# A change to a kernel

A Trainium2 kernel in raw Bass. Each change is traced through the code before it is run; then its result is given, and at the end why.

## The inputs

From the reference program:

~~~python
D_MODEL = 1024
BATCH = 1
SEQ = 256
DEPTH = 2
D_MIX = D_MODEL
GROUP_W = D_MIX // 4
ROPE_THETA = 500000.0
NORM_EPS = 1e-6
Q_BLOCK = 128
NEG = -1e30
FORCE = 1e4
F32 = jnp.float32
MLA_HEADS = 4
MLA_NOPE = 64
MLA_ROPE = 32
MLA_V = GROUP_W // MLA_HEADS
MLA_Q_RANK = 192
MLA_KV_RANK = 128
NSA_HEADS = 4
NSA_HD = GROUP_W // NSA_HEADS
NSA_ROT = NSA_HD // 4
CMP_STRIDE = 16
CMP_LEN = 2 * CMP_STRIDE
SEL_LEN = 64
SEL_TOPN = 16
WINDOW = 512
LRU_W = GROUP_W
LRU_BLOCKS = 4
LRU_BW = LRU_W // LRU_BLOCKS
LRU_C = 8.0
CONV_W = 4
SSD_HEADS = 4
SSD_HD = GROUP_W // SSD_HEADS
SSD_GROUPS = 2
SSD_STATE = 128
SSD_CHUNK = 128
SSD_DI = SSD_HEADS * SSD_HD
SSD_XBC = SSD_DI + 2 * SSD_GROUPS * SSD_STATE
MLA_COLS = MLA_Q_RANK + MLA_KV_RANK + MLA_ROPE
NSA_COLS = NSA_HEADS * NSA_HD + 6 * NSA_HD + 3 * NSA_HEADS
LRU_COLS = 2 * LRU_W
SSD_COLS = SSD_DI + SSD_XBC + SSD_HEADS
IN_COLS = MLA_COLS + NSA_COLS + LRU_COLS + SSD_COLS
D_FF = 3584
N_EXPERTS = 8
TOP_K = 2
~~~

The reference program's inputs, by name, type and shape:

~~~text
x: float32 [1, 256, 1024]
positions: int32 [256]
norm_mix: float32 [2, 1024]
w_in: float32 [2, 1024, 2544]
mla_q_norm: float32 [2, 192]
mla_w_uq: float32 [2, 192, 384]
mla_kv_norm: float32 [2, 128]
mla_w_ukv: float32 [2, 128, 512]
nsa_cmp_pe: float32 [2, 2, 32, 64]
nsa_w_cmp: float32 [2, 2, 2048, 64]
lru_conv_w: float32 [2, 4, 256]
lru_conv_b: float32 [2, 256]
lru_w_gate: float32 [2, 2, 4, 64, 64]
lru_b_gate: float32 [2, 2, 256]
lru_lambda: float32 [2, 256]
ssd_conv_w: float32 [2, 4, 768]
ssd_conv_b: float32 [2, 768]
ssd_dt_bias: float32 [2, 4]
ssd_a_log: float32 [2, 4]
ssd_d: float32 [2, 4]
group_norm: float32 [2, 4, 256]
w_out: float32 [2, 1024, 1024]
norm_ffn: float32 [2, 1024]
ffn_w_gate: float32 [1, 1024, 3584]
ffn_w_up: float32 [1, 1024, 3584]
ffn_w_down: float32 [1, 3584, 1024]
moe_router: float32 [1, 1024, 8]
moe_w_gate: float32 [1, 8, 1024, 3584]
moe_w_up: float32 [1, 8, 1024, 3584]
moe_w_down: float32 [1, 8, 3584, 1024]
norm_final: float32 [1024]
~~~

## The kernel

This version passes the check below. Parts that the changes do not touch are left out, as marked.

~~~python
from contextlib import ExitStack
import numpy as np
import concourse.bass as bass
from concourse import mybir
F32 = mybir.dt.float32
F32R = mybir.dt.float32r
I32 = mybir.dt.int32
U32 = mybir.dt.uint32
ALU = mybir.AluOpType
ACT = mybir.ActivationFunctionType
AX = mybir.AxisListType
P = 128
# ... lines 13 to 17 left out
HD, NROT, NH = 64, 16, 4
CSTRIDE, CLEN = 16, 32
SSD_H, SSD_G = 4, 2
GW = 256
RING = 7
# ... lines 23 to 28 stand in the diff
          ssd_dt_bias, ssd_a_log, ssd_d, group_norm, w_out, norm_ffn, ffn_w_gate, ffn_w_up, ffn_w_down,
          moe_router, moe_w_gate, moe_w_up, moe_w_down, norm_final, out):
    D = x.shape[2]
    S = x.shape[1]
    L = norm_mix.shape[0]
    TB = S // P
    KT = D // P
    FF = ffn_w_gate.shape[2]
    NCH = FF // FC
    FT = FC // P
    NE = moe_w_gate.shape[1]
    NC = S // CSTRIDE - 1
    O_NSA = QR + KVR + ROPE
# ... lines 42 to 51 left out
    MIX_SLOTS, FFN_SLOTS = 14, 6 * NCH
    assert MIX_SLOTS % RING == 0 and FFN_SLOTS % RING == 0
    BASE_MIX = [0, MIX_SLOTS + FFN_SLOTS]
    BASE_FFN = [MIX_SLOTS, 2 * MIX_SLOTS + FFN_SLOTS]
    JOBS = NE + 3
    JT = JOBS + 1
    ctx = ExitStack()
    with ctx:
        def sb(name, shape, dt=F32):
            return ctx.enter_context(nc.sbuf_tensor(name, shape, dt))
        def sem(name):
            return ctx.enter_context(nc.semaphore(name))
        ring = sb("ring", [P, RING, SLOT])
        ident = sb("ident", [P, P])
        upper = sb("upper", [P, P])
        strict = sb("strict", [P, P])
        ones = sb("ones", [P, P])
        cbias = sb("cbias", [P, 2 * P])
        cmask = sb("cmask", [P, TB, NC])
        cmbias = sb("cmbias", [P, TB, NC])
        iota = sb("iota", [P, P])
        minus_half = sb("minus_half", [P, 4])
        prow = sb("prow", [P, L, P])
        par = sb("par", [P, L, P])
# ... lines 76 to 79 left out
        pe_t = sb("pe_t", [P, L, CLEN])
        lru_w = sb("lru_w", [P, L, 2, 2, P])
        ssd_par = sb("ssd_par", [P, L, 3, SSD_H])
        neg_a = sb("neg_a", [P, L, SSD_H])
# ... lines 84 to 90 stand in the diff
        inv = sb("inv", [P, 16])
        ang = sb("ang", [P, TB, 16])
        rk = sb("rk", [P, 2, TB, 16])
        rr = sb("rr", [P, 2, TB, 16])
        trig = sb("trig", [P, 2, TB, 16])
        xres = sb("xres", [P, TB, D])
        hn = sb("hn", [P, TB, D])
        hT = sb("hT", [P, KT, S])
        stat = sb("stat", [P, 44])
        rstd = sb("rstd", [P, 44])
        flag = sb("flag", [P, 1])
# ... lines 102 to 188 left out
        xT_hi = parts("xT_hi", KT, P)
        xT_lo = parts("xT_lo", KT, P)
        xg = take(KT, P)
# ... lines 192 to 195 left out
        pick = take(TB, P)
        tokv = take(TB, 3)
        slotv = take(3)
        slot_w = take(1)
        own_row = take(1)
        spare_row = take(1)
# ... lines 202 to 204 left out
        logit = take(TB, NE)
        top = take(TB, 8)
        topf = take(TB, 8)
        topw = take(4, TB)
        hot = take(2, TB, NE)
        sel = take(TB, NE)
        gatew = take(TB, NE)
        rank1 = take(TB, NE)
        rank = take(TB, JT)
        jgate = take(TB, JT)
        cnt = take(NE)
        ovf = take(NE)
        ovpos = take(NE)
        in_job = take(NE)
        prod8 = take(TB, NE)
        steer_f = take(4)
        topi = sb("topi", [P, TB, 8], U32)
        steer = sb("steer", [1, 4], I32)
        row_from = sb("row_from", [P, 1], U32)
        row_to = sb("row_to", [P, 1], U32)
        normed_rows = nc.dram_tensor("normed_rows", [S, D], F32, kind="Internal").ap()
        sum_rows = nc.dram_tensor("sum_rows", [S + P, D], F32, kind="Internal").ap()
        banks = [ctx.enter_context(nc.psum_tensor(f"bank{i}", [P, 512], F32)) for i in range(8)]
        slot_full = [sem(f"slot_full{i}") for i in range(RING)]
        x_in, prow_in, mixw_in, misc_in = sem("x_in"), sem("prow_in"), sem("mixw_in"), sem("misc_in")
        late_in = sem("late_in")
        pos_in, prow_zero, lru_w_zero = sem("pos_in"), sem("prow_zero"), sem("lru_w_zero")
        consts_ready, inv_ready = sem("consts_ready"), sem("inv_ready")
        pool_chain, dve_chain, act_chain = sem("pool_chain"), sem("dve_chain"), sem("act_chain")
# ... lines 234 to 237 left out
        ms_ready, rstd_ready = sem("ms_ready"), sem("rstd_ready")
        hn_ready, proj_done, res_ready = sem("hn_ready"), sem("proj_done"), sem("res_ready")
# ... lines 240 to 247 left out
        hi_ready, lo_ready, units_used = sem("hi_ready"), sem("lo_ready"), sem("units_used")
        hT_hi_ready, hT_lo_ready = sem("hT_hi_ready"), sem("hT_lo_ready")
        silu_done, hid_ready, hidT_done = sem("silu_done"), sem("hid_ready"), sem("hidT_done")
        hidT_hi_ready, hidT_lo_ready = sem("hidT_hi_ready"), sem("hidT_lo_ready")
        route_logits, route_diff, route_exp = sem("route_logits"), sem("route_diff"), sem("route_exp")
        sel_ready, ranks_done, steer_ready = sem("sel_ready"), sem("ranks_done"), sem("steer_ready")
        pick_ready, slotv_done, from_ready = sem("pick_ready"), sem("slotv_done"), sem("from_ready")
        slotv_took, to_part = sem("slotv_took"), sem("to_part")
        to_ready, hn_stored, sums_stored = sem("to_ready"), sem("hn_stored"), sem("sums_stored")
        xg_in, y_added = sem("xg_in"), sem("y_added")
        sums_in = [sem(f"sums_in{tb}") for tb in range(TB)]
        xg_done, xg_ready = sem("xg_done"), sem("xg_ready")
# ... lines 260 to 265 stand in the diff
                           ("scw", 24), ("scb", 6), ("kvn", 1), ("qn", 2)):
            PR[name] = n
# ... lines 268 to 289 left out
        DENSE = NCH * TB
# ... lines 291 to 303 left out
        def _(pe):
# ... lines 305 to 317 left out
            def turn_normed(norm):
                b = [bank(0) for _ in range(4)]
                for tb in range(TB):
                    pe.wait_ge(hn_ready, TB * norm + tb + 1)
                    for g in range(4):
                        for k in range(2):
                            mm = pe.transpose(b[g][:, (2 * k + tb) * P:(2 * k + tb + 1) * P],
                                              hn[:, tb, (2 * g + k) * P:(2 * g + k + 1) * P], ident[:, :])
                        if tb == TB - 1:
                            give(mm, 0)
                            mark["turned", norm, g] = gave[0] - 3 + g
# ... lines 329 to 337 left out
            def products3(o, x_hi, x_lo, w, start, stop, low):
# ... lines 339 to 341 left out
                return pe.matmul(o, x_lo, w, start=False, stop=False)
            def parts_of(u0, base, at, low):
                if low:
                    pe.wait_ge(lo_ready, u0 + (at + 1))
# ... lines 346 to 355 stand in the diff
                            for k in range(4):
                                t = slice(i * P, (i + 1) * P)
                                mm = products3(banks[bank0 + (c * n + i) % 2][:, :], x_hi[:, 4 * h + k, t],
                                               x_lo[:, 4 * h + k, t], w[:, k, :], h == 0 and k == 0,
                                               h == 1 and k == 3, low)
                    mm.then_inc(units_used, 1)
                def down(c, h):
                    if h == 0:
                        pe.wait_ge(hidT_lo_ready, s0 + n * (c + 1))
# ... lines 365 to 411 left out
            for l in range(L):
# ... lines 413 to 677 left out
                def project_output(i):
# ... lines 679 to 684 left out
                    for tb, low in order:
# ... lines 686 to 692 left out
                        if last and low and tb == 0:
                            mm.then_inc(proj_done, 1)
                    mm.then_inc(units_used, 1)
                turn_output(2)
                project_output(0)
                turn_output(0)
# ... lines 699 to 723 stand in the diff
                    mm = pe.matmul(banks[6][:, 0:3], pick[:, tb, :], tokv[:, tb, :], start=(tb == 0),
# ... lines 725 to 731 stand in the diff
                    mm = pe.transpose(banks[6 + d // 4][:, (d % 4) * P:(d % 4 + 1) * P],
                                      xg_tok[:, d * P:(d + 1) * P], ident[:, :])
                mm.then_inc(xg_done, 1)
            def gather(jobs_before):
                pe.wait_ge(slotv_took, jobs_before + 1)
                pe.wait_ge(from_ready, jobs_before + 1)
                for d in range(KT):
                    for tb in range(TB):
                        mm = pe.matmul(banks[6 + d // 4][:, (d % 4) * P:(d % 4 + 1) * P],
                                       hn[:, tb, d * P:(d + 1) * P], pick[:, tb, :], start=(tb == 0),
                                       stop=(tb == TB - 1))
                mm.then_inc(xg_done, 1)
            def combine(tb, b0):
                for half in range(2):
# ... lines 746 to 755 stand in the diff
                            pe.wait_ge(pickT_ready, spilled + 1)
                            combine(0, 6)
                    if c == 1 and spilled is not None:
                        pe.wait_ge(comb_took, spilled * 2 + 1)
                        combine(1, 6)
                    if c == 3:
                        if spilled is not None:
                            pe.wait_ge(comb_took, spilled * 2 + 2)
                        pe.wait_ge(xg_ready, j + 1)
                        slot_values(j + 1)
                    if c == 5:
                        if rows_in_dram(j, spilled):
# ... lines 768 to 777 stand in the diff
            with pe.Fori(0, 3) as o:
                with pe.If(novf_r > o):
                    job(o + NE, o * FFN_SLOTS + (BASE_FFN[1] + NE * FFN_SLOTS), o * NCH + (DENSE + NE * NCH), o)
            pe.wait_ge(y_ready, novf_r * 2 + (2 * NE + 2))
            pe.wait_ge(pickT_ready, novf_r + 1)
            pe.wait_ge(xg_ready, novf_r + (NE + 1))
# ... lines 784 to 786 left out
        def _(sp):
# ... lines 788 to 864 left out
        def _(pool):
            chain = [0]
            def link(ins):
                chain[0] += 1
                ins.then_inc(pool_chain, 1)
                pool.wait_ge(pool_chain, chain[0])
# ... lines 871 to 893 left out
            link(pool.affine_select(out=cbias[:, P:2 * P], in_=cbias[:, P:2 * P], compare_op=ALU.is_ge, fill=NEG,
                                    base=0, pattern=[[-1, P]], channel_multiplier=1))
            for tb in range(TB):
                for m, fill in ((cmask, 0.0), (cmbias, NEG)):
                    link(pool.affine_select(out=m[:, tb, :], in_=m[:, tb, :], compare_op=ALU.is_ge, fill=fill,
                                            base=tb * P - (CLEN - 1), pattern=[[-CSTRIDE, NC]],
# ... lines 900 to 904 left out
            def roots(n, i=0, last=True):
                c0 = 4 * sets[0] + i
# ... lines 907 to 910 left out
                pool.tensor_tensor(rstd[:, c0:c0 + n], stat[:, c0:c0 + n], minus_half[:, 0:n], ALU.pow)\
                    .then_inc(rstd_ready, 1)
            for l in range(L):
                roots(1, 0, False)
                roots(1, 1)
                if l == 0:
# ... lines 917 to 919 left out
                    for odd in range(2):
                        o = odd * 64
                        pool.dma_start(lru_w[o:o + 64, :, :, :, o:o + 64].rearrange("i l g k j -> i (l g k) j"),
                                       lru_w_gate.rearrange("l g (k q) i j -> q i (l g k) j", q=2)[odd])\
# ... lines 924 to 930 stand in the diff
                roots(2)
                roots(4)
# ... lines 933 to 937 left out
            for tb in range(TB):
                pool.wait_ge(hn_ready, TB * (2 * L - 1) + tb + 1)
                pool.dma_start(normed_rows[tb * P:(tb + 1) * P, :], hn[:, tb, :]).then_inc(hn_stored, 16)
            for r0, tb in ((0, 0), (P, 1), (S, 0)):
                pool.dma_start(sum_rows[r0:r0 + P, :], xres[:, tb, :]).then_inc(sums_stored, 16)
            def gather(jobs_before):
                pool.wait_ge(from_ready, jobs_before + 1)
                pool.indirect_dma_start(xg_tok, None, normed_rows,
                                        bass.IndirectOffsetOnAxis(ap=row_from[:, 0:1], axis=0)).then_inc(xg_in, 16)
            def add_rows(jobs_before):
                pool.wait_ge(to_ready, jobs_before + 1)
                pool.wait_ge(y_ready, jobs_before * 2 + 2)
                pool.indirect_dma_start(sum_rows, bass.IndirectOffsetOnAxis(ap=row_to[:, 0:1], axis=0), ysb[:, :],
# ... lines 951 to 957 stand in the diff
                    gather(j + 1)
            pool.wait_ge(y_added, 16 * NE)
            for tb in range(TB):
                pool.dma_start(xres[:, tb, :], sum_rows[tb * P:(tb + 1) * P, :]).then_inc(sums_in[tb], 16)
# ... lines 962 to 964 left out
        def _(act):
            chain = [0]
            took = [0]
            def link(ins):
                chain[0] += 1
                ins.then_inc(act_chain, 1)
                act.wait_ge(act_chain, chain[0])
# ... lines 972 to 984 left out
            fills = [0] * RING
            def split(p, dmas=1, n=512):
                fills[p % RING] += 16 * dmas
                act.wait_ge(slot_full[p % RING], fills[p % RING])
                if p >= SPLIT:
                    act.wait_ge(units_used, p - SPLIT + 1)
                dst = w_hi[:, p % SPLIT, :].rearrange("p (k n) -> p k n", k=4)
                act.activation(dst[:, :, 0:n], slot_k(p)[:, :, 0:n], ACT.Copy).then_inc(hi_ready, 1)
# ... lines 993 to 997 left out
            def ffn(n, base, u0, s0, fill0, filled0, ahead, more=None):
                landed = [0] * RING
                def split(at):
                    i = (base + at) % RING
                    landed[i] += 16
                    if at < ahead:
                        return
                    act.wait_ge(slot_full[i], fill0 + (filled0[i] + landed[i]))
                    act.wait_ge(units_used, u0 + (at - SPLIT + 1))
                    act.activation(w_hi[:, (base + at) % SPLIT, :], ring[:, i, :], ACT.Copy).then_inc(hi_ready, 1)
# ... lines 1008 to 1031 left out
            for l in range(L):
# ... lines 1033 to 1168 left out
                for i, q in enumerate(W_OUT_ORDER):
# ... lines 1170 to 1173 left out
                    else:
                        act.wait_ge(dve_took, mark["yT", l, 2 if q == 3 else q])
                    act.activation(yT_hi[:, 2 * q:2 * q + 2, :], yT[:, 2 * q:2 * q + 2, :], ACT.Copy)\
# ... lines 1177 to 1187 stand in the diff
                    split(p + 16)
                    ffn(TB, BASE_FFN[0], BASE_FFN[0], 0, 0, filled0, 3)
                    fills[:] = [n + 16 * FFN_SLOTS // RING for n in filled0]
            act.wait_ge(route_diff, 1)
            act.activation(topw[:, 1, :], topw[:, 0, :], ACT.Exp).then_inc(route_exp, 1)
            PER_JOB = 16 * FFN_SLOTS // RING
            def weighted_output(u0, jobs_before):
                act.wait_ge(units_used, u0)
                act.wait_ge(to_ready, jobs_before + 1)
                for half in range(2):
                    act.activation(ysb[:, half * 512:(half + 1) * 512], banks[4 + half][:, :], ACT.Copy,
                                   scale=slot_w[:, 0:1]).then_inc(y_ready, 1)
            def plain_output(u0):
                act.wait_ge(units_used, u0)
                for half in range(2):
                    act.activation(ysb[:, half * 512:(half + 1) * 512], banks[4 + half][:, :], ACT.Copy)\
                        .then_inc(y_ready, 1)
            def split_tokens(jobs_before, u_read=None):
                act.wait_ge(xg_ready, jobs_before + 1)
# ... lines 1207 to 1223 stand in the diff
            novf_r = act.value_load(steer[0:1, 3:4], min_val=0, max_val=3)
            with act.Fori(0, 3) as o:
# ... lines 1226 to 1229 left out
        def _(dve):
            chain = [0]
            took = [0]
            def link(ins):
                chain[0] += 1
                ins.then_inc(dve_chain, 1)
                dve.wait_ge(dve_chain, chain[0])
            counts = {}
            def signal(ins, name, s):
                counts[name] = counts.get(name, TB if name == "hn" else 0) + 1
                ins.then_inc(s, 1)
                dve.wait_ge(s, counts[name])
# ... lines 1242 to 1283 left out
            def normed(l2, turn_set):
                for tb in range(TB if l2 else 0):
                    dve.wait_ge(rstd_ready, 7 * (l2 // 2) + 5 * (l2 % 2) + tb + 1)
                    signal(dve.tensor_scalar(hn[:, tb, :], xres[:, tb, :],
                                             rstd[:, 4 * turn_set + tb:4 * turn_set + tb + 1], None, ALU.mult),
                           "hn", hn_ready)
                l, which = divmod(l2, 2)
                c0 = PR["ffn" if which else "mix"]
                for g in range(6):
                    if g < 4:
                        b = filled()
                        gain = par[:, l, c0 + 2 * g:c0 + 2 * g + 2].unsqueeze(2).broadcast_to([P, 2, S])
                        take_bank(dve.tensor_tensor(hT[:, 2 * g:2 * g + 2, :],
                                                    b[:, :].rearrange("p (k t) -> p k t", k=2), gain, ALU.mult))
                    if g >= 2 and l2 < 3:
                        dve.wait_ge(hT_hi_ready, 4 * l2 + g - 1)
                        at = slice(2 * (g - 2), 2 * (g - 1))
                        dve.tensor_tensor(hT_lo[:, at, :], hT[:, at, :], hT_hi[:, at, :].bitcast(F32), ALU.subtract)\
                            .then_inc(hT_lo_ready, 1)
# ... lines 1303 to 1311 left out
            def split(p, n=512):
                dve.wait_ge(hi_ready, p + 1)
                hi = w_hi[:, p % SPLIT, :].bitcast(F32).rearrange("p (k n) -> p k n", k=4)
# ... lines 1315 to 1327 stand in the diff
                    if at < ahead:
                        return
                    dve.wait_ge(hi_ready, u0 + (at + 1))
                    v = (base + at) % SPLIT
                    dve.tensor_tensor(w_lo[:, v, :], ring[:, (base + at) % RING, :], w_hi[:, v, :].bitcast(F32),
                                      ALU.subtract).then_inc(lo_ready, 1)
                def turned(c):
                    for i in range(n):
                        v = (c * n + i) % 2
                        dve.wait_ge(hidT_hi_ready, s0 + (c * n + i + 1))
# ... lines 1338 to 1366 left out
            for l in range(L):
                p = BASE_MIX[l]
                (qtok, kcat, vtok, xb, xbc, qT, kT, nqT, kvcT, ksT, kwT, kcT, vc, nacs, cin, xtok, xdt, dec1,
                 dec0) = mix_bufs[l]
                link(dve.memset(lraw[:, 0:2, 0:3], 0.0))
# ... lines 1372 to 1377 stand in the diff
                split(p + 1)
                if l == 0:
# ... lines 1380 to 1441 left out
                def conv(dst, raw, w, bias_, n, lo, hi):
                    for i in range(lo, hi):
                        link(dve.tensor_scalar(dst[:, i, :], raw[:, i, 0:S], pcol(l, w, i), pcol(l, bias_, i),
                                               ALU.mult, ALU.add))
                        for t in range(1, 4):
                            ins = dve.scalar_tensor_tensor(out=dst[:, i, :], in0=raw[:, i, t:t + S],
# ... lines 1448 to 1469 left out
                for i in range(2):
                    src = kvcT[:, 16 * i:16 * i + 16 * NC].rearrange("p (n j) -> p j n", j=16)
                    pos = pe_t[:, l, 16 * i:16 * i + 16].unsqueeze(2).broadcast_to([P, 16, NC])
                    ins = dve.tensor_tensor(cin[:, 16 * i:16 * i + 16, :], src, pos, ALU.add)
# ... lines 1474 to 1500 left out
                def outputs(n):
# ... lines 1502 to 1513 left out
                    if br in ("win", "cmp"):
                        ins = dve.tensor_tensor(ob[:, tb, :], ob[:, tb, :], ot[:, :], ALU.add)
# ... lines 1516 to 1520 left out
                for n in range(len(AJ) + 2):
# ... lines 1522 to 1596 left out
                    if n == 5:
# ... lines 1598 to 1601 left out
                        for d, w in ((dec0, S), (dec1, P)):
                            b = filled()
                            for g_ in range(SSD_G):
                                v = d[:, 2 * g_:2 * g_ + 2, :]
                                sc = b[:, g_ * w:(g_ + 1) * w].unsqueeze(1).broadcast_to([P, 2, w])
                                ins = dve.tensor_tensor(v, v, sc, ALU.mult)
# ... lines 1608 to 1632 left out
                    if n == 9:
                        dve.wait_ge(lru_act, 5 * l + 5)
                        link(dve.reciprocal(lrstd[:, :], lrstd[:, :]))
                        for i in range(2):
                            ins = dve.scalar_tensor_tensor(out=yT[:, 4 + i, :], in0=lgate[:, i, :],
# ... lines 1638 to 1652 left out
                def turned_output(grp):
                    b = filled()
                    gain = par[:, l, PR["grp"] + 2 * grp:PR["grp"] + 2 * grp + 2].unsqueeze(2)\
# ... lines 1656 to 1679 left out
                turned_output(0)
                turned_output(1)
                split_output(2)
# ... lines 1683 to 1695 stand in the diff
                    ffn(TB, BASE_FFN[0], BASE_FFN[0], 0, 3)
                    dve.wait_ge(proj_done, 2)
                    add_sums(0)
                    dve.wait_ge(units_used, BASE_FFN[0] + FFN_SLOTS)
                    add_sums(1)
            def rows_to(jobs_before):
                dve.wait_ge(y_added, jobs_before * 16)
                dve.wait_ge(slotv_took, jobs_before)
                dve.tensor_copy(slot_w[:, :], slotv[:, 1:2])
                dve.scalar_tensor_tensor(out=spare_part[:, :], in0=slotv[:, 2:3], scalar=-1.0, in1=spare_row[:, :],
# ... lines 1706 to 1749 stand in the diff
                    ins = dve.tensor_scalar(tokv[:, tb, 1:2], ones[:, 0:1], jgate[:, tb, bass.ds(j, 1)], None, ALU.mult)
                ins.then_inc(pick_ready, 1)
            def rows_from(jobs_before):
                dve.wait_ge(slotv_done, jobs_before + 1)
                dve.tensor_copy(slotv[:, :], banks[6][:, 0:3]).then_inc(slotv_took, 1)
                dve.tensor_copy(row_from[:, :], banks[6][:, 0:1]).then_inc(from_ready, 1)
            def gathered(jobs_before):
                dve.wait_ge(xg_done, jobs_before + 1)
                for i in range(2):
                    gain = par[:, 1, PR["ffn"] + 4 * i:PR["ffn"] + 4 * i + 4].unsqueeze(2).broadcast_to([P, 4, P])
                    ins = dve.tensor_tensor(xg[:, 4 * i:4 * i + 4, :],
                                            banks[6 + i][:, :].rearrange("p (d t) -> p d t", d=4), gain, ALU.mult)
                ins.then_inc(xg_ready, 1)
            def split_tokens(jobs_before):
# ... lines 1764 to 1774 stand in the diff
                for src, dst in ((rank1, rank), (gatew, jgate)):
                    link(dve.tensor_tensor(prod8[:, :, :], src[:, :, :], pickj, ALU.mult))
                    link(dve.tensor_reduce(dst[:, :, NE + o:NE + o + 1], prod8[:, :, :], AX.X, ALU.add))
                link(dve.tensor_scalar(rank[:, :, NE + o:NE + o + 1], rank[:, :, NE + o:NE + o + 1], -1.0 - P, None,
# ... lines 1779 to 1788 stand in the diff
                    ins = dve.tensor_scalar(tok_at[:, tb:tb + 1], slotv[:, 0:1], float(-tb * P), None, ALU.add)
                ins.then_inc(tok_at_ready, 1)
# ... lines 1791 to 1795 left out
            def add_combined(tb, b0, blocks_before):
                dve.wait_ge(comb_done, blocks_before + 1)
                for half in range(2):
                    r = xres[:, tb, half * 512:(half + 1) * 512]
# ... lines 1800 to 1806 stand in the diff
                        if rows_in_dram(j, spilled):
                            rows_to(j + 1)
                        elif spilled is None:
                            turned_picks(j + 1, 1)
                        else:
                            turned_picks(j + 1, spilled + 2)
                        picks(j + 1)
                    if c == 3:
# ... lines 1815 to 1824 stand in the diff
            novf_r = dve.value_load(steer[0:1, 3:4], min_val=0, max_val=3)
            with dve.Fori(0, 3) as o:
# ... lines 1827 to 1855 left out
~~~

## The check

Each version is built for the chip and then run in the instruction-level simulator with its race detector on. The run must end, and the outputs must be finite and agree with the reference within bounds. A version can fail by a data race, a semaphore race, a deadlock, NaN or inf, wrong values, a read of memory that it has not written, or a refusal by the build. The simulator fills memory that was never written with NaN and refuses most reads of bytes that still belong to an earlier tile.

## Change 1, to the kernel above

~~~diff
--- before.py
+++ after.py
@@ -23,6 +23,7 @@
 SLOT = 2048
 FC = 512
 SPLIT = 3
+RW = 64
 W_OUT_ORDER = (2, 3, 0, 1)
 def trunk(nc, x, positions, norm_mix, w_in, mla_q_norm, mla_w_uq, mla_kv_norm, mla_w_ukv, nsa_cmp_pe,
           nsa_w_cmp, lru_conv_w, lru_conv_b, lru_w_gate, lru_b_gate, lru_lambda, ssd_conv_w, ssd_conv_b,
@@ -84,7 +85,8 @@
         lru_c = sb("lru_c", [P, L, 4])
         lru_t = sb("lru_t", [P, L, 6, 2])
         half_b = sb("half_b", [P, L, 4])
-        router = sb("router", [P, KT, NE])
+        router = sb("router", [P, RW + (KT - 1) * NE])
+        flag2 = sb("flag2", [P, 1])
         gfin = sb("gfin", [P, D])
         pos_i = sb("pos_i", [P, TB], I32)
         pos_f = sb("pos_f", [P, TB])
@@ -260,6 +262,10 @@
         xT_hi_ready, xT_lo_ready = sem("xT_hi_ready"), sem("xT_lo_ready")
         y_ready, tok_at_ready, pickT_ready = sem("y_ready"), sem("tok_at_ready"), sem("pickT_ready")
         comb_done, comb_took = sem("comb_done"), sem("comb_took")
+        half_added, raw_turned = sem("half_added"), sem("raw_turned")
+        raw_act, raw_dve, router_ready = sem("raw_act"), sem("raw_dve"), sem("router_ready")
+        pick0_ready, xg0_done, xg0_took = sem("pick0_ready"), sem("xg0_done"), sem("xg0_took")
+        x0_hi, x0_lo = sem("x0_hi"), sem("x0_lo")
         out_ready, out_stored = sem("out_ready"), sem("out_stored")
         PR, n = {}, 0
         for name, rows in (("mix", 8), ("ffn", 8), ("grp", 8), ("lcw", 8), ("lcb", 2), ("lbg", 4), ("lam", 2),
@@ -346,10 +352,12 @@
                 else:
                     pe.wait_ge(hi_ready, u0 + (at + 1))
                 return (w_lo if low else w_hi)[:, (base + at) % SPLIT, :]
-            def ffn(n, base, x_hi, x_lo, u0, s0, more=None):
+            def ffn(n, base, x_hi, x_lo, u0, s0, more=None, first=False):
                 def project(bank0, c, h, at):
                     if n == TB and bank0 == 0 and c == 0:
                         pe.wait_ge(hT_lo_ready, 4 + 2 * h + 2)
+                    if first and bank0 == 0 and c == 0:
+                        pe.wait_ge(x0_lo, h + 1)
                     for low in (False, True):
                         w = parts_of(u0, base, at, low).rearrange("p (k n) -> p k n", k=4)
                         for i in range(n):
@@ -699,25 +707,49 @@
                 turn_output(1)
                 for i in range(1, 4):
                     project_output(i)
-                turn_normed(2 * l + 1)
+                if l == 0:
+                    turn_normed(2 * l + 1)
                 pe.wait_ge(act_took, gave[1])
                 pe.wait_ge(dve_took, gave[0])
                 if l == 0:
                     ffn(TB, BASE_FFN[0], hT_hi, hT_lo, BASE_FFN[0], 0)
                     pe.wait_ge(res_ready, 4)
-            pe.wait_ge(late_in, 16 * 2)
             for tb in range(TB):
+                for h in range(2):
+                    pe.wait_ge(half_added, 2 * tb + h + 1)
+                    for i in range(4):
+                        d = 4 * h + i
+                        mm = pe.transpose(banks[2 * tb + h][:, i * P:(i + 1) * P], xres[:, tb, d * P:(d + 1) * P],
+                                          ident[:, :])
+                    mm.then_inc(raw_turned, 1)
+            def fill_time(times):
+                for _ in range(times):
+                    pe.matmul(banks[5][:, 0:2 * P], ident[:, :], cbias[:, :], start=True, stop=True)
+            pe.wait_ge(router_ready, 1)
+            for tb, took in ((0, raw_act), (1, raw_dve)):
+                pe.wait_ge(took, 2)
                 for k in range(KT):
-                    mm = pe.matmul(banks[0][:, tb * NE:(tb + 1) * NE], hT[:, k, tb * P:(tb + 1) * P],
-                                   router[:, k, :], start=(k == 0), stop=(k == KT - 1))
-            mm.then_inc(route_logits, 1)
+                    mm = pe.matmul(banks[0][:, tb * RW:(tb + 1) * RW], hT[:, k, tb * P:(tb + 1) * P],
+                                   router[:, k * NE:k * NE + RW], start=(k == 0), stop=(k == KT - 1))
+                mm.then_inc(route_logits, 1)
+            fill_time(3)
             pe.wait_ge(sel_ready, 1)
             pe.matmul(banks[1][:, 0:NE], strict[:, :], sel[:, 0, :], start=True, stop=True)
             pe.matmul(banks[1][:, NE:2 * NE], ones[:, :], sel[:, 0, :], start=True, stop=False)
-            pe.matmul(banks[1][:, NE:2 * NE], strict[:, :], sel[:, 1, :], start=False, stop=True)
+            pe.matmul(banks[1][:, NE:2 * NE], strict[:, :], sel[:, 1, :], start=False, stop=True)\
+                .then_inc(ranks_done, 1)
             pe.matmul(banks[1][:, 2 * NE:3 * NE], ones[:, :], sel[:, 0, :], start=True, stop=False)
             pe.matmul(banks[1][:, 2 * NE:3 * NE], ones[:, :], sel[:, 1, :], start=False, stop=True)\
                 .then_inc(ranks_done, 1)
+            fill_time(1)
+            pe.wait_ge(pick0_ready, 1)
+            pe.wait_ge(hn_ready, TB * 2 * L)
+            for d in range(KT):
+                for tb in range(TB):
+                    mm = pe.matmul(banks[6 + d // 4][:, (d % 4) * P:(d % 4 + 1) * P], hn[:, tb, d * P:(d + 1) * P],
+                                   pick[:, tb, :], start=(tb == 0), stop=(tb == TB - 1))
+                if d % 4 == 3:
+                    mm.then_inc(xg0_done, 1)
             def slot_values(jobs_before):
                 pe.wait_ge(pick_ready, jobs_before + 1)
                 for tb in range(TB):
@@ -725,7 +757,7 @@
                                    stop=(tb == TB - 1))
                 mm.then_inc(slotv_done, 1)
             def turn_tokens(jobs_before):
-                pe.wait_ge(xg_in, jobs_before * 16 + 16)
+                pe.wait_ge(xg_in, jobs_before * 16)
                 pe.wait_ge(slotv_took, jobs_before + 1)
                 pe.wait_ge(from_ready, jobs_before + 1)
                 for d in range(KT):
@@ -746,10 +778,11 @@
                     mm = pe.matmul(banks[b0 + half][:, :], pickT[:, tb, :], ysb[:, half * 512:(half + 1) * 512],
                                    start=True, stop=True)
                 mm.then_inc(comb_done, 1)
-            slot_values(0)
-            turn_tokens(0)
             def job(j, u0, s0, spilled=None):
+                first = isinstance(j, int) and j == 0
                 def more(c):
+                    if first and c == 1:
+                        slot_values(0)
                     if c == 0:
                         pe.wait_ge(y_ready, 2 * j + 2)
                         if spilled is not None:
@@ -768,10 +801,12 @@
                             turn_tokens(j + 1)
                         else:
                             gather(j + 1)
-                pe.wait_ge(xT_lo_ready, j + 1)
-                ffn(1, BASE_FFN[1], xT_hi, xT_lo, u0, s0, more)
-            with pe.Fori(0, NE - 1) as e:
-                job(e, e * FFN_SLOTS + BASE_FFN[1], e * NCH + DENSE)
+                if not first:
+                    pe.wait_ge(xT_lo_ready, j + 1)
+                ffn(1, BASE_FFN[1], xT_hi, xT_lo, u0, s0, more, first)
+            job(0, BASE_FFN[1], DENSE)
+            with pe.Fori(0, NE - 2) as e:
+                job(e + 1, e * FFN_SLOTS + (BASE_FFN[1] + FFN_SLOTS), e * NCH + (DENSE + NCH))
             job(NE - 1, (NE - 1) * FFN_SLOTS + BASE_FFN[1], (NE - 1) * NCH + DENSE)
             pe.wait_ge(steer_ready, 1)
             novf_r = pe.value_load(steer[0:1, 3:4], min_val=0, max_val=3)
@@ -924,7 +959,8 @@
                             .then_inc(misc_in, 16)
                     pool.wait_ge(lo_ready, 6)
                     mixer_weights(0)
-                    pool.dma_start(router[:, :, :], moe_router[0].rearrange("(k p) e -> p k e", p=P))\
+                    pool.dma_start(router[:, 0:KT * NE].rearrange("p (k e) -> p k e", k=KT),
+                                   moe_router[0].rearrange("(k p) e -> p k e", p=P))\
                         .then_inc(late_in, 16)
                     pool.dma_start(gfin[:, :], norm_final[:].partition_broadcast(P)).then_inc(late_in, 16)
                 roots(4)
@@ -951,7 +987,6 @@
                                         None, compute_op=ALU.add).then_inc(y_added, 16)
             pool.wait_ge(hn_stored, 16 * TB)
             pool.wait_ge(sums_stored, 16 * (TB + 1))
-            gather(0)
             for j in range(NE):
                 add_rows(j)
                 if j < NE - 1:
@@ -1177,11 +1212,20 @@
                         .then_inc(yT_hi_ready, 1)
                 split(p + 13)
                 filled0 = list(fills)
-                if l == 0:
-                    split(p + 14)
+                split(p + 14)
                 for tb in range(TB):
                     act.wait_ge(res_ready, 4 * l + tb + 1)
                     mean_square(5 * l + 4, tb, xres[:, tb, :], D, hn[:, tb, :])
+                    if l == 1 and tb == 0:
+                        for h in range(2):
+                            act.wait_ge(raw_turned, h + 1)
+                            act.activation(hT[:, 4 * h:4 * h + 4, 0:P],
+                                           banks[h][:, :].rearrange("p (k t) -> p k t", k=4), ACT.Copy)\
+                                .then_inc(raw_act, 1)
+                if l == 1:
+                    split(p + 15)
+                    split(p + 16)
+                    fills[:] = filled0
                 if l == 0:
                     split(p + 15)
                     split_input(1)
@@ -1207,17 +1251,23 @@
                 if u_read is not None:
                     act.wait_ge(units_used, u_read)
                 act.activation(xT_hi[:, :, :], xg[:, :, :], ACT.Copy).then_inc(xT_hi_ready, 1)
-            split_tokens(0)
+            for h in range(2):
+                act.wait_ge(xg0_took, h + 1)
+                act.activation(xT_hi[:, 4 * h:4 * h + 4, :], xg[:, 4 * h:4 * h + 4, :], ACT.Copy).then_inc(x0_hi, 1)
+            act.wait_ge(x0_hi, 2)
+            act.activation(flag2[:, :], ones[:, 0:1], ACT.Copy).then_inc(xT_hi_ready, 1)
             def job(j, u0, s0, spilled=None):
+                ahead = 3 if isinstance(j, int) and j == 0 else 0
                 def more():
                     if spilled is None:
                         weighted_output(u0, j)
                     else:
                         plain_output(u0)
-                ffn(1, BASE_FFN[1], u0, s0, j * PER_JOB, fills, 0, more)
+                ffn(1, BASE_FFN[1], u0, s0, j * PER_JOB, fills, ahead, more)
                 split_tokens(j + 1, u0 + (at_up(NCH - 1, 1) + 1))
-            with act.Fori(0, NE - 1) as e:
-                job(e, e * FFN_SLOTS + BASE_FFN[1], e * NCH + DENSE)
+            job(0, BASE_FFN[1], DENSE)
+            with act.Fori(0, NE - 2) as e:
+                job(e + 1, e * FFN_SLOTS + (BASE_FFN[1] + FFN_SLOTS), e * NCH + (DENSE + NCH))
             job(NE - 1, (NE - 1) * FFN_SLOTS + BASE_FFN[1], (NE - 1) * NCH + DENSE)
             act.wait_ge(y_added, 16 * NE)
             act.wait_ge(steer_ready, 1)
@@ -1315,13 +1365,17 @@
                 dst = w_lo[:, p % SPLIT, :].rearrange("p (k n) -> p k n", k=4)
                 dve.tensor_tensor(dst[:, :, 0:n], slot_k(p)[:, :, 0:n], hi[:, :, 0:n], ALU.subtract)\
                     .then_inc(lo_ready, 1)
-            def add_sums(tb):
+            def add_sums(tb, by_half=False):
                 for half in range(2):
                     r = xres[:, tb, half * 512:(half + 1) * 512]
                     ins = dve.tensor_tensor(r, r, banks[4 + 2 * tb + half][:, :], ALU.add)
+                    if by_half:
+                        signal(ins, "half", half_added)
                     if half == 1:
+                        if by_half:
+                            ins = dve.tensor_copy(flag[:, 0:1], ones[:, 0:1])
                         signal(ins, "res", res_ready)
-                    else:
+                    elif not by_half:
                         link(ins)
             def ffn(n, base, u0, s0, ahead, more=None):
                 def split(at):
@@ -1372,6 +1426,11 @@
                 link(dve.memset(xraw[:, :, 0:3], 0.0))
                 if l > 0:
                     split(p)
+                    dve.wait_ge(late_in, 16 * 2)
+                    link(dve.memset(router[:, KT * NE:RW + (KT - 1) * NE], 0.0))
+                    gain = par[:, 1, PR["ffn"]:PR["ffn"] + KT].unsqueeze(2).broadcast_to([P, KT, NE])
+                    folded = router[:, 0:KT * NE].rearrange("p (k e) -> p k e", k=KT)
+                    signal(dve.tensor_tensor(folded, folded, gain, ALU.mult), "router", router_ready)
                 normed(2 * l, 5 * l)
                 if l == 0:
                     split(p)
@@ -1683,13 +1742,23 @@
                 split(p + 12)
                 split_output(3)
                 split(p + 13)
+                split(p + 14)
+                if l == 1:
+                    link(dve.memset(slotv[:, :], 0.0))
+                    link(dve.tensor_tensor_reduce(pick[:, 0, :], ident[:, :], iota[:, :], 1.0, 0.0, ALU.mult, ALU.add,
+                                                  own_row[:, 0:1]))
+                    link(dve.tensor_scalar(spare_row[:, :], own_row[:, :], float(S), None, ALU.add))
+                    for tb in range(TB):
+                        link(dve.tensor_scalar(tokv[:, tb, 0:1], own_row[:, :], float(tb * P), None, ALU.add))
+                    link(dve.memset(tokv[:, :, 2:3], 1.0))
+                    link(dve.tensor_copy(slot_w[:, :], slotv[:, 1:2]))
+                    dve.tensor_copy(row_to[:, :], spare_row[:, :]).then_inc(to_ready, 1)
+                dve.wait_ge(proj_done, 2 * l + 1)
+                add_sums(0, l == 1)
+                dve.wait_ge(units_used, p + 14)
+                add_sums(1, l == 1)
                 if l == 0:
-                    split(p + 14)
-                dve.wait_ge(proj_done, 2 * l + 1)
-                add_sums(0)
-                dve.wait_ge(units_used, p + 14)
-                add_sums(1)
-                normed(2 * l + 1, 5 * l + 4)
+                    normed(2 * l + 1, 5 * l + 4)
                 if l == 0:
                     split(p + 15)
                     split(p + 16)
@@ -1706,44 +1775,55 @@
                                          op0=ALU.add, op1=ALU.mult).then_inc(to_part, 1)
                 dve.wait_ge(to_part, jobs_before)
                 dve.tensor_tensor(row_to[:, :], slotv[:, 0:1], spare_part[:, :], ALU.subtract).then_inc(to_ready, 1)
-            link(dve.memset(slotv[:, :], 0.0))
-            link(dve.tensor_tensor_reduce(pick[:, 0, :], ident[:, :], iota[:, :], 1.0, 0.0, ALU.mult, ALU.add,
-                                          own_row[:, 0:1]))
-            link(dve.tensor_scalar(spare_row[:, :], own_row[:, :], float(S), None, ALU.add))
+            for h in range(2):
+                dve.wait_ge(raw_turned, 2 + h + 1)
+                dve.tensor_copy(hT[:, 4 * h:4 * h + 4, P:2 * P],
+                                banks[2 + h][:, :].rearrange("p (k t) -> p k t", k=4)).then_inc(raw_dve, 1)
+            link(dve.memset(rank[:, :, NE:JT], -1.0))
+            link(dve.memset(jgate[:, :, NE:JT], 0.0))
+            c0 = 4 * (5 * (L - 1) + 4)
             for tb in range(TB):
-                link(dve.tensor_scalar(tokv[:, tb, 0:1], own_row[:, :], float(tb * P), None, ALU.add))
-            link(dve.memset(tokv[:, :, 2:3], 1.0))
-            link(dve.tensor_copy(slot_w[:, :], slotv[:, 1:2]))
-            dve.tensor_copy(row_to[:, :], spare_row[:, :]).then_inc(to_ready, 1)
-            dve.wait_ge(route_logits, 1)
-            link(dve.tensor_copy(logit[:, :, :], banks[0][:, 0:TB * NE].rearrange("p (t e) -> p t e", t=TB)))
-            for tb in range(TB):
+                r = rstd[:, c0 + tb:c0 + tb + 1]
+                dve.wait_ge(rstd_ready, 7 * (L - 1) + 5 + tb + 1)
+                signal(dve.tensor_scalar(hn[:, tb, :], xres[:, tb, :], r, None, ALU.mult), "hn", hn_ready)
+                dve.wait_ge(route_logits, tb + 1)
+                link(dve.tensor_scalar(logit[:, tb, :], banks[0][:, tb * RW:tb * RW + NE], r, None, ALU.mult))
                 link(dve.max(out=top[:, tb, :], in_=logit[:, tb, :]))
                 link(dve.max_index(out=topi[:, tb, :], in_max=top[:, tb, :], in_values=logit[:, tb, :]))
             link(dve.tensor_copy(topf[:, :, :], topi[:, :, :]))
-            signal(dve.tensor_tensor(topw[:, 0, :], top[:, :, 1], top[:, :, 0], ALU.subtract), "diff", route_diff)
             for i in range(2):
                 for tb in range(TB):
                     link(dve.tensor_scalar(hot[:, i, tb, :], iota[:, 0:NE], topf[:, tb, i:i + 1], None,
                                            ALU.is_equal))
             signal(dve.tensor_tensor(sel[:, :, :], hot[:, 0, :, :], hot[:, 1, :, :], ALU.add), "sel", sel_ready)
-            dve.wait_ge(route_exp, 1)
-            link(dve.tensor_scalar(topw[:, 2, :], topw[:, 1, :], 1.0, None, ALU.add))
-            link(dve.reciprocal(topw[:, 2, :], topw[:, 2, :]))
-            link(dve.tensor_tensor(topw[:, 3, :], topw[:, 1, :], topw[:, 2, :], ALU.mult))
-            for tb in range(TB):
-                link(dve.tensor_scalar(gatew[:, tb, :], hot[:, 0, tb, :], topw[:, 2, tb:tb + 1], None, ALU.mult))
-                link(dve.scalar_tensor_tensor(out=gatew[:, tb, :], in0=hot[:, 1, tb, :],
-                                              scalar=topw[:, 3, tb:tb + 1], in1=gatew[:, tb, :], op0=ALU.mult,
-                                              op1=ALU.add))
+            signal(dve.tensor_tensor(topw[:, 0, :], top[:, :, 1], top[:, :, 0], ALU.subtract), "diff", route_diff)
             dve.wait_ge(ranks_done, 1)
             link(dve.scalar_tensor_tensor(out=rank1[:, :, :],
                                           in0=banks[1][:, 0:TB * NE].rearrange("p (t e) -> p t e", t=TB), scalar=1.0,
                                           in1=sel[:, :, :], op0=ALU.add, op1=ALU.mult))
-            link(dve.memset(rank[:, :, NE:JT], -1.0))
-            link(dve.memset(jgate[:, :, NE:JT], 0.0))
             link(dve.tensor_scalar(rank[:, :, 0:NE], rank1[:, :, :], -1.0, None, ALU.add))
-            link(dve.tensor_copy(jgate[:, :, 0:NE], gatew[:, :, :]))
+            for tb in range(TB):
+                ins = dve.tensor_scalar(pick[:, tb, :], iota[:, :], rank[:, tb, 0:1], None, ALU.is_equal)
+                if tb == 0:
+                    link(ins)
+                else:
+                    signal(ins, "pick0", pick0_ready)
+            dve.wait_ge(ranks_done, 2)
+            link(dve.tensor_copy(cnt[:, :], banks[1][:, 2 * NE:3 * NE]))
+            def gates_of_tokens():
+                dve.wait_ge(route_exp, 1)
+                link(dve.tensor_scalar(topw[:, 2, :], topw[:, 1, :], 1.0, None, ALU.add))
+                link(dve.reciprocal(topw[:, 2, :], topw[:, 2, :]))
+                link(dve.tensor_tensor(topw[:, 3, :], topw[:, 1, :], topw[:, 2, :], ALU.mult))
+                for tb in range(TB):
+                    link(dve.tensor_scalar(gatew[:, tb, :], hot[:, 0, tb, :], topw[:, 2, tb:tb + 1], None, ALU.mult))
+                    link(dve.scalar_tensor_tensor(out=gatew[:, tb, :], in0=hot[:, 1, tb, :],
+                                                  scalar=topw[:, 3, tb:tb + 1], in1=gatew[:, tb, :], op0=ALU.mult,
+                                                  op1=ALU.add))
+                link(dve.tensor_copy(jgate[:, :, 0:NE], gatew[:, :, :]))
+                for tb in range(TB):
+                    ins = dve.tensor_scalar(tokv[:, tb, 1:2], ones[:, 0:1], jgate[:, tb, 0:1], None, ALU.mult)
+                ins.then_inc(pick_ready, 1)
             def picks(j):
                 for tb in range(TB):
                     dve.tensor_scalar(pick[:, tb, :], iota[:, :], rank[:, tb, bass.ds(j, 1)], None, ALU.is_equal)
@@ -1764,11 +1844,10 @@
                 dve.wait_ge(xT_hi_ready, jobs_before + 1)
                 dve.tensor_tensor(xT_lo[:, :, :], xg[:, :, :], xT_hi[:, :, :].bitcast(F32), ALU.subtract)\
                     .then_inc(xT_lo_ready, 1)
-            picks(0)
-            rows_from(0)
-            link(dve.tensor_scalar(ovf[:, :], banks[1][:, 2 * NE:3 * NE], float(P), None, ALU.is_gt))
-            link(dve.tensor_tensor_scan(ovpos[:, :], ones[:, 0:NE], ovf[:, :], 0.0, ALU.mult, ALU.add))
-            for o in range(3):
+            def crowded():
+                link(dve.tensor_scalar(ovf[:, :], cnt[:, :], float(P), None, ALU.is_gt))
+                link(dve.tensor_tensor_scan(ovpos[:, :], ones[:, 0:NE], ovf[:, :], 0.0, ALU.mult, ALU.add))
+            def spill(o):
                 link(dve.scalar_tensor_tensor(out=in_job[:, :], in0=ovpos[:, :], scalar=float(o + 1), in1=ovf[:, :],
                                               op0=ALU.is_equal, op1=ALU.mult))
                 pickj = in_job[:, :].unsqueeze(1).broadcast_to([P, TB, NE])
@@ -1779,10 +1858,28 @@
                                        ALU.add))
                 link(dve.tensor_tensor(prod8[:, 0, :], in_job[:, :], iota[:, 0:NE], ALU.mult))
                 link(dve.tensor_reduce(steer_f[:, o:o + 1], prod8[:, 0, :], AX.X, ALU.add))
-            link(dve.tensor_reduce(steer_f[:, 3:4], ovf[:, :], AX.X, ALU.add))
-            signal(dve.tensor_copy(steer[0:1, :], steer_f[0:1, :]), "steer", steer_ready)
-            gathered(0)
-            split_tokens(0)
+            def steered():
+                link(dve.tensor_reduce(steer_f[:, 3:4], ovf[:, :], AX.X, ALU.add))
+                signal(dve.tensor_copy(steer[0:1, :], steer_f[0:1, :]), "steer", steer_ready)
+            def gathered0(h):
+                dve.wait_ge(xg0_done, h + 1)
+                gain = par[:, 1, PR["ffn"] + 4 * h:PR["ffn"] + 4 * h + 4].unsqueeze(2).broadcast_to([P, 4, P])
+                signal(dve.tensor_tensor(xg[:, 4 * h:4 * h + 4, :],
+                                         banks[6 + h][:, :].rearrange("p (d t) -> p d t", d=4), gain, ALU.mult),
+                       "xg0", xg0_took)
+            def split0(h):
+                dve.wait_ge(x0_hi, h + 1)
+                dve.tensor_tensor(xT_lo[:, 4 * h:4 * h + 4, :], xg[:, 4 * h:4 * h + 4, :],
+                                  xT_hi[:, 4 * h:4 * h + 4, :].bitcast(F32), ALU.subtract).then_inc(x0_lo, 1)
+            gathered0(0)
+            split0(0)
+            gathered0(1)
+            dve.tensor_copy(flag[:, 0:1], ones[:, 0:1]).then_inc(xg_ready, 1)
+            split0(1)
+            dve.wait_ge(x0_lo, 2)
+            dve.tensor_copy(flag[:, 0:1], ones[:, 0:1]).then_inc(xT_lo_ready, 1)
+            split(BASE_FFN[1] + 1)
+            split(BASE_FFN[1] + 2)
             def turned_picks(jobs_before, spilled):
                 dve.wait_ge(slotv_took, jobs_before)
                 for tb in range(TB):
@@ -1800,7 +1897,17 @@
                     ins = dve.tensor_tensor(r, r, banks[b0 + half][:, :], ALU.add)
                 ins.then_inc(comb_took, 1)
             def job(j, u0, s0, spilled=None):
+                first = isinstance(j, int) and j == 0
                 def more(c):
+                    if first and c == 0:
+                        gates_of_tokens()
+                    if first and c == 1:
+                        rows_from(0)
+                        crowded()
+                    if first and c in (3, 4, 6):
+                        spill((3, 4, 6).index(c))
+                    if first and c == 6:
+                        steered()
                     if c < TB and spilled is not None:
                         add_combined(c, 6, spilled * 2 + c)
                     if c == 2:
@@ -1815,10 +1922,11 @@
                         rows_from(j + 1)
                     if c == 5:
                         gathered(j + 1)
-                ffn(1, BASE_FFN[1], u0, s0, 0, more)
+                ffn(1, BASE_FFN[1], u0, s0, 3 if first else 0, more)
                 split_tokens(j + 1)
-            with dve.Fori(0, NE - 1) as e:
-                job(e, e * FFN_SLOTS + BASE_FFN[1], e * NCH + DENSE)
+            job(0, BASE_FFN[1], DENSE)
+            with dve.Fori(0, NE - 2) as e:
+                job(e + 1, e * FFN_SLOTS + (BASE_FFN[1] + FFN_SLOTS), e * NCH + (DENSE + NCH))
             job(NE - 1, (NE - 1) * FFN_SLOTS + BASE_FFN[1], (NE - 1) * NCH + DENSE)
             for tb in range(TB):
                 dve.wait_ge(sums_in[tb], 16)
~~~

### Trace

1. The diff, hunk by hunk.
- Constant `RW = 64`.
- `router` becomes [P, 64 + 7*8] = [P, 120]; `flag2` is added.
- New semaphores: `half_added, raw_turned, raw_act, raw_dve, router_ready, pick0_ready, xg0_done, xg0_took, x0_hi, x0_lo`.
- PE `ffn` gains `first`, with a wait on `x0_lo`.
- PE layer 1: `turn_normed(3)` goes. Raw transposes go to banks 0-3, router matmuls to bank 0, fill matmuls to bank 5, `ranks_done` is raised twice, and job 0's gather goes into banks 6-7 with `xg0_done`.
- PE `turn_tokens` waits `xg_in` at one job less. `slot_values(0)` moves into job 0 and `turn_tokens(0)` goes. Job 0 is unrolled.
- Pool: router DMA shape changes and `gather(0)` goes.
- ACT: `split(p+14..16)` in layer 1, raw copies into `hT`, halves of `xT_hi`, `ahead` 3 for job 0.
- DVE: `add_sums` by half, router fold, early constants, per-block routing, gates and spill inside job 0, `gathered0`/`split0`, and `gathered(0)` and `split_tokens(0)` removed.

2. Router extent. k=7 reads columns 56..120, and the tile is 120 wide. The DMA fills 0..64 and `dve.memset(router[:, KT * NE:RW + (KT - 1) * NE], 0.0)` fills 64..120. The fold waits for both late DMAs at 32, and PE waits `router_ready` 1. Columns 8..63 of each product are unwanted neighbours' columns, but DVE reads only `tb * RW:tb * RW + NE`. Written and ordered.

3. Algebra. The old logit was (x·rstd·gain)·W; now it is (x·(gain·W))·rstd with `r` a per-token scalar on the partitions. It is the same value up to rounding.

4. Raw transposes. Banks 0-3 are written after `act_took` and `dve_took` cover every given bank. `xres` halves are read after `half_added` 1..4. ACT copies banks 0,1 at `raw_turned` 1,2; DVE copies banks 2,3 at 3,4. Router matmuls overwrite bank 0 only after `raw_act` 2, so after ACT's reads. `fill_time` writes bank 5 after all four `half_added`, so after `add_sums(0)` read it. `ident` and `cbias` are finite fp32.

5. Does bank 0 see two engines at once? `route_logits` reaches 1 after tb=0. DVE then reads bank 0 columns 0..8, while PE may go on with tb=1 into columns 64..128 of the same bank, since `raw_dve` 2 was given before DVE's loop. Nothing orders the pair. The Trainium skill's PSUM page says same bank and quadrant collides even at disjoint columns. The same shape occurs in bank 1: after `ranks_done` 1 DVE reads columns 0..16 while PE writes 16..24. These overlaps depend on timing; bytes are disjoint, so whether the detector reports them is not shown.

6. Weight slots. With p = BASE_MIX[1], p+14 = BASE_FFN[1]. ACT splits p+14, p+15, p+16 waiting `units_used` p+12, p+13, p+14; DVE splits p+14 early and p+15, p+16 before job 0. With `ahead` 3, both skip at 0,1,2. `landed` still rises for those three, and `fills[:] = filled0` restores the base. The counts `hi_ready` and `lo_ready` stay at one per unit.

7. Early constants. `slotv`, `pick`, `tokv`, `own_row` and `row_to` are now written before `proj_done`. All but `row_to` come from `take`; its layout against the mixer buffers is left out, so aliasing cannot be judged.

8. Counts for job 0 to job 1, semaphore by semaphore.
- `xg_in`: Pool's first gather is now gather(1), giving 16. PE's `turn_tokens(1)` waits 1*16 = 16. Matched.
- `xT_hi_ready`: ACT's `flag2` copy gives 1, and `split_tokens(1)` makes 2; DVE waits 2. Matched.
- `xT_lo_ready`: the flag copy gives 1, `split_tokens(1)` gives 2; PE job 1 waits 2. Matched.
- `xg_ready`: the flag copy gives 1, and PE at c=3 of job 0 waits 1. Matched.
- `pick_ready`: `gates_of_tokens` gives 1; `slot_values(0)` waits 1. `slotv_done` becomes 1 by `slot_values(0)`, `slotv_took` and `from_ready` by `rows_from(0)`. Matched.
- `xg_done`: question, who now makes the first increment? Only PE's `turn_tokens` and `gather` end in `mm.then_inc(xg_done, 1)`. The new job 0 gather ends in `mm.then_inc(xg0_done, 1)`, and `turn_tokens(0)` is deleted.

9. The wait on `xg_done` stands in DVE's `gathered`, outside every hunk: `dve.wait_ge(xg_done, jobs_before + 1)`. In the old code `turn_tokens(0)` made 1 and `gathered(0)` waited 1; `turn_tokens(1)` made 2 and `gathered(1)` waited 2. Now job 0 at c=5 has PE run `turn_tokens(1)`, bringing `xg_done` to 1, while DVE at c=5 runs `gathered(j + 1)` = `gathered(1)`, which waits for 2.

10. Can a later increment free it? The second comes from `turn_tokens(2)`, inside PE's job 1. Job 1 opens with `pe.wait_ge(xT_lo_ready, j + 1)` = 2. That second increment comes from DVE's `split_tokens(1)`, issued after job 0's `ffn`, so behind the blocked `gathered(1)`. Within job 0, too, PE soon needs `lo_ready` for weight units DVE has not split. ACT's `split_tokens(1)` waits `xg_ready` 2, which also comes from `gathered(1)`. The cycle is closed, whatever the timing. NCH is 3584/512 = 7, so c=5 exists.

11. Could `xg_done` be raised elsewhere in unprinted lines? The old wait matched one increment per job from PE exactly, job 0 included; a missing increment leaves it one short. The two defining functions and the job 0 block are all printed.

12. The remaining pieces. `crowded` at c=1 uses `cnt`, copied after `ranks_done` 2, and `spill` at c=3,4,6 uses its `ovf` and `ovpos`. `gates_of_tokens` at c=0 fills `jgate` before spill 0 at c=3. In `slot_values(0)`, bank 6 is rewritten after `gathered0(0)` has read it, because `pick_ready` comes later on DVE. Nothing there alters the finding.

13. Weighing. The bank 0 and bank 1 overlaps would come earlier in time, but only if two streams meet on a bank and the check works by bank; they are possible. The missing `xg_done` increment is certain on every schedule: DVE waits for 2 with 1 available. The forecast is a hang in job 0 of the experts, with a PSUM conflict report as the lesser alternative.

Verdict before the run: it deadlocks (chance of passing: 3 in 100).

### Result

The version failed with a data race.

~~~text
PsumBankConflict: PSUM bank conflict (core 0): DVE READ(bank0) and the earlier PE WRITE(bank0) both use PSUM bank 0, partitions 0-31, and nothing orders them: the earlier instruction is PE instruction #2706 and engine DVE is only synchronized with PE instructions through #2698.
Prior Instruction I-3251 :  PE Matmult out=[dt.float32@bank0_set+64:[[512, 128], [1, 64]]] in=[dt.float32@router_set+56:[[120, 128], [1, 64]], dt.float32@hT_set+1920:[[2048, 128], [1, 128]]] start_tensor_calc=False stop_tensor_calc=True tile_size=(128, 128) tile_position=(0, 0)  update:S[route_logits]++1
Current Instruction I-10210 : DVE TensorScalarPtr wait:S[route_logits]>=1 out=[dt.float32@work_set+23599:[[24832, 128], [1, 8]]] in=[dt.float32@bank0_set:[[512, 128], [1, 8]], dt.float32@rstd_set+36:[[44, 128], [1, 1]]] op0=AluOpType.mult reverse0=False op1=AluOpType.bypass reverse1=False apply_transpose=False is_tensor_scalar_addr=False is_scalar_tensor_tensor=False is_tensor_tensor_scan=False negate_second_output=False  update:S[dve_chain]++1
~~~

## Trying a fix

Step 5 found this: PE #2706 writes bank0+64 for tb=1 while I-10210 reads bank 0 on `route_logits` 1. Move tb=1 to bank 2 and the counts, bank 1's same slip, to bank 3. Steps 8 to 10's short `xg_done` wait is also mended.

~~~diff
--- before.py
+++ after.py
@@ -730,5 +730,5 @@
                 pe.wait_ge(took, 2)
                 for k in range(KT):
-                    mm = pe.matmul(banks[0][:, tb * RW:(tb + 1) * RW], hT[:, k, tb * P:(tb + 1) * P],
+                    mm = pe.matmul(banks[2 * tb][:, 0:RW], hT[:, k, tb * P:(tb + 1) * P],
                                    router[:, k * NE:k * NE + RW], start=(k == 0), stop=(k == KT - 1))
                 mm.then_inc(route_logits, 1)
@@ -739,6 +739,6 @@
             pe.matmul(banks[1][:, NE:2 * NE], strict[:, :], sel[:, 1, :], start=False, stop=True)\
                 .then_inc(ranks_done, 1)
-            pe.matmul(banks[1][:, 2 * NE:3 * NE], ones[:, :], sel[:, 0, :], start=True, stop=False)
-            pe.matmul(banks[1][:, 2 * NE:3 * NE], ones[:, :], sel[:, 1, :], start=False, stop=True)\
+            pe.matmul(banks[3][:, 0:NE], ones[:, :], sel[:, 0, :], start=True, stop=False)
+            pe.matmul(banks[3][:, 0:NE], ones[:, :], sel[:, 1, :], start=False, stop=True)\
                 .then_inc(ranks_done, 1)
             fill_time(1)
@@ -1788,5 +1788,5 @@
                 signal(dve.tensor_scalar(hn[:, tb, :], xres[:, tb, :], r, None, ALU.mult), "hn", hn_ready)
                 dve.wait_ge(route_logits, tb + 1)
-                link(dve.tensor_scalar(logit[:, tb, :], banks[0][:, tb * RW:tb * RW + NE], r, None, ALU.mult))
+                link(dve.tensor_scalar(logit[:, tb, :], banks[2 * tb][:, 0:NE], r, None, ALU.mult))
                 link(dve.max(out=top[:, tb, :], in_=logit[:, tb, :]))
                 link(dve.max_index(out=topi[:, tb, :], in_max=top[:, tb, :], in_values=logit[:, tb, :]))
@@ -1810,5 +1810,5 @@
                     signal(ins, "pick0", pick0_ready)
             dve.wait_ge(ranks_done, 2)
-            link(dve.tensor_copy(cnt[:, :], banks[1][:, 2 * NE:3 * NE]))
+            link(dve.tensor_copy(cnt[:, :], banks[3][:, 0:NE]))
             def gates_of_tokens():
                 dve.wait_ge(route_exp, 1)
@@ -1835,5 +1835,5 @@
                 dve.tensor_copy(row_from[:, :], banks[6][:, 0:1]).then_inc(from_ready, 1)
             def gathered(jobs_before):
-                dve.wait_ge(xg_done, jobs_before + 1)
+                dve.wait_ge(xg_done, jobs_before)
                 for i in range(2):
                     gain = par[:, 1, PR["ffn"] + 4 * i:PR["ffn"] + 4 * i + 4].unsqueeze(2).broadcast_to([P, 4, P])
~~~

Both overlaps now use separate banks. `raw_dve` 2 frees banks 2 and 3 first; `sel_ready` and `x0_lo` 1 follow their DVE reads before job 0 projects. `gathered(1)` waits for 1, which `turn_tokens(1)` gives, and later jobs match one increment each. The remaining risk lies in left-out lines: another `xg_done` waiter, an early `steer_ready` wait, or aliasing in the buffers from `take`. These seem less likely than a pass. Chance of passing: 77 in 100.

The patched version passed the check.

The run confirms that the patched version passes; it was not run on a chip. The patch cures the fault and gives up nothing of the change: PE's second block and totals may still overlap DVE's reads. Waiting for `route_logits` 2 before the first read would also order bank 0, but lose that overlap. The bank 3 and `xg_done` hunks were not tested alone. The forecast's remaining risks rested on left-out lines.

## Why change 1 failed

The deciding rule, in the message and the Trainium skill's PSUM page alike, is bank and 32-partition quadrant: disjoint columns do not separate two engines. The failing check asks for an ordering, not for an observed overlap. Before the change, `route_logits` and `ranks_done` were each raised once, after all the products of their bank.

A chip would be exposed too: overlapping accesses raise PSUM_COLLISION, and a colliding read may return wrong data. No run shows that they meet in time.

The trace in hindsight. Step 5 found the exact pair and wrote "Nothing orders the pair", then left open whether the detector reports disjoint bytes. Step 13 therefore called it "possible" and ranked it below the hang. The check counts PSUM bank conflicts as races. The order is missing on every schedule, and the check meets the pair earlier: the routing loop precedes job 0, where the hang sits. "These overlaps depend on timing" is true of the collision on silicon, not of the missing order. For the same reason step 13's condition "only if two streams meet on a bank" is false of the check.

Steps 8 to 11 hold by count. That hang was not run, since the race stopped the simulation first. The patched version does not have it: `gathered` there waits for `jobs_before`.

To carry over. When one semaphore increment after several matmul groups is split into one per group, check whether PE's next group writes the PSUM bank, in a 32-partition quadrant, that the early reader on another engine now reads. Disjoint columns do not help, and an unordered pair met earlier outranks a certain hang met later.
